# A change to a kernel

A Trainium2 kernel in raw Bass. Each change is traced through the code before it is run; then its result is given, and at the end why.

## The inputs

From the reference program:

~~~python
D_MODEL = 1024
BATCH = 1
SEQ = 256
DEPTH = 2
DEC_BATCH = 1
DEC_SEQ = 32
PAST_LEN = 512
CHUNK = 64
N_A = DEPTH // 2
N_B = DEPTH - N_A
HEAD_DIM = 64
N_HEADS = D_MODEL // HEAD_DIM
DECAY_LORA = 64
AAA_LORA = 64
GATE_LORA = 128
N_GROUPS = 4
EXP_PER_GROUP = 4
N_EXPERTS = N_GROUPS * EXP_PER_GROUP
EXP_HIDDEN = 256
TOP_K_INNER = 2
Q_BLOCK = 128
FORGET_BIAS = 2.0
ALPHA = (2.0 * DEPTH) ** 0.25
BETA = (8.0 * DEPTH) ** -0.25
LN_EPS = 1e-5
GN_EPS = 64e-5
F32 = jnp.float32
kernel_name = 'yoco_rwkv7_fox_hmoe_step'
~~~

The reference program's inputs, by name, type and shape:

~~~text
x_prompt: float32 [1, 256, 1024]
x_sample: float32 [1, 32, 1024]
state_shift: float32 [1, 1, 1024]
state_wkv: float32 [1, 1, 16, 64, 64]
cache_k: float32 [1, 512, 16, 64]
cache_v: float32 [1, 512, 16, 64]
cache_logf: float32 [1, 512, 16]
c_prompt: float32 [1, 1024]
c_sample: float32 [1, 1024]
ada_w: float32 [2, 1024, 6144]
ada_b: float32 [2, 6144]
ln_g: float32 [2, 2, 1024]
ln_b: float32 [2, 2, 1024]
a_mu: float32 [1, 6, 1024]
a_w_rkv: float32 [1, 3, 1024, 1024]
a_w0: float32 [1, 1024]
a_w1: float32 [1, 1024, 64]
a_w2: float32 [1, 64, 1024]
a_a0: float32 [1, 1024]
a_a1: float32 [1, 1024, 64]
a_a2: float32 [1, 64, 1024]
a_g1: float32 [1, 1024, 128]
a_g2: float32 [1, 128, 1024]
a_k_k: float32 [1, 1024]
a_k_a: float32 [1, 1024]
a_r_k: float32 [1, 16, 64]
a_lnx_g: float32 [1, 1024]
a_lnx_b: float32 [1, 1024]
a_w_o: float32 [1, 1024, 1024]
kv_w: float32 [1024, 2048]
f_w: float32 [1024, 16]
f_b: float32 [16]
b_wq: float32 [1, 1024, 1024]
b_wo: float32 [1, 1024, 1024]
rg_w: float32 [2, 1024, 4]
rg_b: float32 [2, 4]
re_w: float32 [2, 1024, 16]
re_b: float32 [2, 16]
exp_wg: float32 [2, 16, 1024, 256]
exp_wu: float32 [2, 16, 1024, 256]
exp_wd: float32 [2, 16, 256, 1024]
~~~

## The kernel

This version passes the check below. Parts that the changes do not touch are left out, as marked.

~~~python
from contextlib import ExitStack
import concourse.bass as bass
import numpy as np
from concourse import mybir
F32 = mybir.dt.float32
I32 = mybir.dt.int32
ALU = mybir.AluOpType
ACT = mybir.ActivationFunctionType
AX = mybir.AxisListType.X
P = 128
D, KT = 1024, 8
TP, TS = 256, 32
T = TP + TS
NTT = 3
TOK = (128, 128, 32)
# ... lines 16 to 18 left out
NG, EPG, NE = 4, 4, 16
FH = 256
C = 64
TROWS = 384
JMAX = 8
# ... lines 24 to 29 stand in the diff
ACOL = KT * T
GC = 2 * T
NGRP = 4
WCOL = KT * 512
ECOL = KT * 512 + 2 * D
NSLOT = 4
ADA_SLOTS = 24
ADA_TURN = 4
ADA_TURNS = ADA_SLOTS // ADA_TURN
# ... lines 39 to 41 left out
VEC = {n: i * KT for i, n in enumerate(
# ... lines 43 to 57 left out
class Chain:
    def __init__(self, eng, sem):
        self.eng, self.sem, self.base, self.k, self.turn, self.per = eng, sem, 0, 0, None, 0
    def did(self, ins):
        self.k += 1
        return ins.then_inc(self.sem, 1)
    def settle(self):
        at = self.base + self.k
        self.eng.wait_ge(self.sem, at if self.turn is None else self.turn * self.per + at)
    def link(self, ins):
        self.did(ins)
        self.settle()
    def until(self, mark):
        self.eng.wait_ge(self.sem, self.base + mark)
    def enter(self, turn, per):
        self.base, self.k, self.turn, self.per = self.base + self.k, 0, turn, per
# ... lines 74 to 106 left out
        self.at = {}
# ... lines 108 to 124 left out
    before, last = {}, {}
    for job, b0 in BANK.items():
        banks = range(b0, b0 + (2 if job[:-1] == "KR" else 1))
        before[job] = sorted({last[b] for b in banks if b in last})
# ... lines 129 to 163 left out
    before, last = {}, {}
    for job, b0 in ABANK.items():
        banks = range(b0, b0 + (2 if job[:-1] in ("S", "SS", "ST") else 1))
        before[job] = sorted({last[b] for b in banks if b in last})
# ... lines 168 to 171 left out
def build(nc, I, O):
    ctx = ExitStack()
    with ctx:
# ... lines 175 to 184 left out
        ring = sb("ring", [P, 2 * WCOL])
# ... lines 186 to 188 left out
        TBL = sb("TBL", [P, NE * 4], I32)
        IDXJ = [sb(f"IDXJ{b}", [P, 4], I32) for b in range(2)]
        JI = [sb(f"JI{i}", [1, 28], I32) for i in range(2)]
# ... lines 192 to 198 left out
        arena = sb("arena", [P, ARENA])
        ps = ctx.enter_context(nc.psum_tensor("ps", [P, 8, 512], F32))
# ... lines 201 to 204 left out
        def cut(a, n):
            assert a + n <= ARENA, (a, n, ARENA)
            return arena[:, a:a + n]
        def act_flat(i):
            return cut(i * ACOL, ACOL)
        def acts(i):
            return act_flat(i).rearrange("p (k t) -> p k t", k=KT)
# ... lines 212 to 214 left out
        def co(name, rows=P, cols=P):
            return con[0:rows, CONST[name]:CONST[name] + cols]
        ident, ones = co("ident"), co("ones")
# ... lines 218 to 233 left out
        zsum_, ssum, lnm2 = (lnw[:, i * T:(i + 1) * T] for i in range(3))
        lnmu, lnr = zsum_, ssum
# ... lines 236 to 242 left out
        at = [10 * ACOL]
        def take(n):
            at[0] += n
            return cut(at[0] - n, n)
# ... lines 247 to 268 left out
        stP = [pairs(take(512)) for _ in range(2)]
        assert at[0] <= ARENA - 512
        def wkv_tokens(i):
            return (TP, TS) if i == 0 else ((i - 1) * C, C)
# ... lines 273 to 276 left out
        at = [7 * ACOL]
        vt = take(2 * D).rearrange("p (j d) -> p j d", j=2)
        vtS = take(D)
        Pp = [[take(384) for _ in range(2)] for _ in range(2)]
        PT = [[take(384) for _ in range(2)] for _ in range(2)]
        Ps, PsT, PsT5 = ([take(n) for _ in range(2)] for n in (NKEY, 512, 128))
        CK, CV = ([take(1024) for _ in range(2)] for _ in range(2))
        sm = take(32)
        nF = take(T)
        nFS = take(NKEY)
# ... lines 287 to 300 stand in the diff
        at = [5 * ACOL]
        RT = take(16 * NTT * 16).rearrange("p (a b) -> p a b", a=16)
        JT = take(8 * JMAX * 16).rearrange("p (a b) -> p a b", a=8)
        LG = take(NTT * 20).rearrange("p (i n) -> p i n", i=NTT)
        lgf = take(T)[0:20]
        assert at[0] <= 6 * ACOL
        at = [2 * ACOL]
        xselT = [take(512) for _ in range(2)]
# ... lines 309 to 314 stand in the diff
                return cut((6 * ACOL, 6 * ACOL + WCOL, 3 * ACOL, 11 * ACOL)[j], WCOL)
            if turn == 3:
                return er[0][:, 0:WCOL] if j == ADA_TURN - 1 else cut(ARENA - 512 - NSLOT * ECOL + j * WCOL, WCOL)
# ... lines 318 to 324 stand in the diff
            lora2_done lora2_act kk_sq norm_mm norm_root bc_mm kk_ready ka_ready decay_ready pre_ready prod_ready norm_inv bonus_mm bonus_done
# ... lines 326 to 332 stand in the diff
            o_ydve o_scat o_over z_in0 z_in1 zsum zt_mm zt_free
            fw_in attn_small f_mm f_act f_neg f_scan nf_ready kv_out logf_out g_in0 g_in1 att_mm att_dve att_act
            out_done o_free passed dve_ch act_ch pool_ch""".split()
# ... lines 336 to 339 left out
        def constant(eng):
            eng.sem_inc(s["passed"], 1)
        def further(eng, layer):
            n = eng.value_load(JI[layer][0:1, 24:25], min_val=0, max_val=JMAX // 2)
            before = eng.value_load(JI[0][0:1, 24:25], min_val=0, max_val=JMAX // 2) if layer else 0
            return n, before
        @block.sync
        def _(sp):
            sp.dma_start(vec[:], I["vecs"]).then_inc(s["consts_in"], 16)
            sp.dma_start(con[:], I["consts"]).then_inc(s["consts_in"], 16)
            sp.dma_start(small[:], I["small"]).then_inc(s["consts_in"], 16)
            sp.dma_start(act_flat(A_X), I["x"]).then_inc(s["x_in"], 16)
            def weights(slot, j):
                sp.dma_start(wslot[j].rearrange("p k n -> p (k n)"),
                             I["w"][bass.ds(slot, 1)].rearrange("a p n -> p (a n)")).then_inc(wready[j], 16)
# ... lines 355 to 357 left out
            def ada_weights(turn, j):
                sp.dma_start(ada_buf(turn, j), I["w"][turn * ADA_TURN + j]).then_inc(s[f"ada_in{j}"], 16)
# ... lines 360 to 363 left out
            sp.dma_start(lw, I["lora"]).then_inc(s["lora_in"], 16)
# ... lines 365 to 367 left out
            for turn in (1, 2):
                for j in range(ADA_TURN):
                    if turn > 1 or j:
                        sp.wait_ge(s["ada_done"], turn * ADA_TURN + j)
                    ada_weights(turn, j)
            sp.wait_ge(s["ada_done"], 3 * ADA_TURN)
# ... lines 374 to 381 left out
            def gate_up_dma(e, layer):
                sp.dma_start(er[e % NSLOT][:, 0:WCOL], I["experts"][e + layer * NE][:, 0:WCOL])\
                    .then_inc(s[f"e_in{e % NSLOT}"], 16)
            def down_dma(e, layer):
                sp.dma_start(er[e % NSLOT][:, WCOL:ECOL], I["experts"][e + layer * NE][:, WCOL:ECOL])\
                    .then_inc(s[f"e_dn{e % NSLOT}"], 16)
            def moe_loads(layer):
                sp.dma_start(rw[:], I["rw"][layer]).then_inc(s["rw_in"], 16)
# ... lines 390 to 400 left out
                for e in range(NSLOT, NE):
                    sp.wait_ge(s["gu_mm"], layer * NE + e - NSLOT + 1)
                    gate_up_dma(e, layer)
                    sp.wait_ge(s["dn_mm"], layer * NE + e - NSLOT + 1)
# ... lines 405 to 407 left out
                with sp.If(np_ > 0):
                    with sp.Fori(0, np_) as j:
                        sp.wait_ge(s["o_dn"], (before + j) * 2 + AHEAD)
                        for b in range(2):
                            sp.wait_ge(s["dn_mm"], (layer + 1) * NE - NSLOT + 1 + b)
# ... lines 413 to 426 stand in the diff
            for piece in range(4 * ADA_TURN, ADA_SLOTS):
                if piece > 4 * ADA_TURN:
                    sp.wait_ge(s["ada_done"], piece)
                ada_weights(piece // ADA_TURN, piece % ADA_TURN)
            half(7, 0)
            sp.wait_ge(s["ada_done"], ADA_SLOTS)
            moe_loads(1)
            sp.wait_ge(s["x_ready"], 4 * KT)
# ... lines 435 to 442 left out
        def _(pe):
            mm = nc.tensor.matmul
# ... lines 445 to 463 left out
            def ada_slot(turn, j):
                pe.wait_ge(s[f"ada_in{j}"], 16 * (turn + 1))
                if turn in (2, 4, 5) and j == 0:
                    pe.wait_ge(s["mod_ready"], turn * ADA_TURN)
                if turn == 4 and j == 0:
                    pe.wait_ge(s["f_neg"], 1)
                buf = ada_buf(turn, j)
                w = buf.rearrange("p (k q n) -> p k q n", k=2, q=4)
                for k in range(2):
                    for q in range(4):
                        last = mm(ps[32 * q:32 * q + 32, ADA_BANK[turn], :], c2[:, 2 * j + k, :], w[:, k, q, :],
                                  start=j == 0 and k == 0, stop=j == ADA_TURN - 1 and k == 1)
                last.then_inc(s["ada_done"], 1)
            def ada_columns(turn):
                pe.wait_ge(s["ada_rows"], turn + 1)
                if turn:
                    pe.wait_ge(s["mod_ready"], turn * ADA_TURN)
# ... lines 481 to 526 left out
            project(0, mixed(0), ready=lambda k: pe.wait_ge(s["mix_ready"], k + 1))
# ... lines 528 to 658 left out
            for k in range(KT):
# ... lines 660 to 662 left out
                mm(ps[:, k % 4, 0:T], co("bones"), acts(A_A)[:, k, :], start=True, stop=True)\
                    .then_inc(s["bonus_mm"], 1)
            pe.wait_ge(s["bonus_done"], KT)
            for k in range(KT):
                if k >= 4:
                    pe.wait_ge(s["gn_cent"], k - 3)
                mm(ps[:, k % 4, 0:T], co("bmean"), acts(A_Y)[:, k, :], start=True, stop=True)\
# ... lines 670 to 672 left out
            for k in range(KT):
                if k >= 4:
                    pe.wait_ge(s["gn_rstd"], k - 3)
                mm(ps[:, k % 4, 0:T], co("bmean"), acts(A_A)[:, k, :], start=True, stop=True)\
# ... lines 677 to 692 stand in the diff
                for k in range(KT):
                    pe.wait_ge(s["h_ready"], H0 + 2 * KT * layer + k + 1)
                    pe.wait_ge(s["hs_ready"], KT * layer + k + 1)
                    last = mm(ps[0:20, 0, 0:T], r[:, k, :], Hh[:, k, :], start=k == 0, stop=k == KT - 1)
                last.then_inc(s["lg_mm"], 1)
                pe.wait_ge(s["lg_act"], layer + 1)
                for i, n in enumerate(TOK):
                    last = tr(ps[0:n, 1, i * 20:(i + 1) * 20], lgf[:, i * P:i * P + n], 20)
                last.then_inc(s["lg_t"], 1)
                for i, n in enumerate(TOK):
# ... lines 703 to 708 left out
                mask = RT[:, 8, :].rearrange("p (i e) -> p i e", i=3)
                for i, n in enumerate(TOK):
                    o = ps[:, 0, i * 16:(i + 1) * 16]
                    for i2 in range(i):
                        mm(o, ones, mask[:, i2, :], start=i2 == 0, stop=False)
# ... lines 714 to 733 stand in the diff
                    return last
                def gate_up(slot, b):
                    for k in range(KT):
                        o = k % 4 * P + k // 4 * C
                        for j in range(2):
                            last = mm(ps[64 * j:64 * j + 64, 2 + b, 0:256], xselT[b][:, o:o + C],
# ... lines 740 to 743 left out
                def down(slot, b):
                    for f in range(2):
                        for n in range(2):
                            last = mm(ps[64 * n:64 * n + 64, 4 + b, :], hidT[b][:, f * C:(f + 1) * C],
# ... lines 748 to 750 left out
                def step_t(e):
                    pe.wait_ge(s[f"gath{e % NSLOT}"], 16 * (layer * NE // NSLOT + e // NSLOT + 1))
                    rows_in(xsel[e % NSLOT], e % 2).then_inc(s["xt_mm"], 1)
                def step_u(e):
                    pe.wait_ge(s[f"e_in{e % NSLOT}"], 16 * (layer * NE // NSLOT + e // NSLOT + 1))
                    pe.wait_ge(s["xt_act"], n0 + e + 1)
                    gate_up(e % NSLOT, e % 2).then_inc(s["gu_mm"], 1)
# ... lines 758 to 760 left out
                def step_d(e):
                    pe.wait_ge(s["ht2_ready"], n0 + e + 1)
                    pe.wait_ge(s[f"e_dn{e % NSLOT}"], 16 * (layer * NE // NSLOT + e // NSLOT + 1))
                    if n0 + e >= 2:
                        pe.wait_ge(s["y_dve"], n0 + e - 1 + AHEAD)
                    down(e % NSLOT, e % 2).then_inc(s["dn_mm"], 1)
                step_t(0)
                for e in range(NE):
# ... lines 769 to 774 stand in the diff
                step_d(NE - 1)
                pe.wait_ge(s["jobs_ready"], layer + 1)
                np_, base = further(pe, layer)
                with pe.If(np_ > 0):
                    with pe.Fori(0, np_) as j:
# ... lines 780 to 790 left out
                        pe.wait_ge(s["y_dve"], (layer + 1) * NE + AHEAD)
                        pe.wait_ge(s["o_ydve"], n * 2 + AHEAD)
                        for b in range(2):
# ... lines 794 to 802 stand in the diff
                        pe.wait_ge(s["zsum"], 2 * layer + k // 4 + 1)
                    if c >= 4:
                        pe.wait_ge(s["zt_free"], c - 3)
# ... lines 806 to 818 stand in the diff
            fwv = fw.rearrange("p (k n) -> p k n", k=KT)
            for k in range(KT):
                last = mm(ps[0:80, 7, 0:T], fwv[:, k, :], X[:, k, :], start=k == 0, stop=k == KT - 1)
# ... lines 822 to 824 left out
            Q, Kf, Vf = acts(A_Q), acts(A_KO), acts(A_VO)
            n16 = (slice(0, 16), slice(64, 80))
            def attend(job):
# ... lines 828 to 831 left out
                if name[:3] == "ada":
                    ada_slot(t, int(name[3]))
# ... lines 834 to 935 left out
        def _(dve):
            V = nc.vector
            ch = Chain(dve, s["dve_ch"])
            did, settle, link = ch.did, ch.settle, ch.link
# ... lines 940 to 972 left out
            dve.wait_ge(s["mod_ready"], ADA_TURN)
# ... lines 974 to 976 left out
            dve.sem_inc(s["mod_go"], 1)
# ... lines 978 to 1007 left out
            dve.sem_inc(s["decay_ready"], 1)
# ... lines 1009 to 1021 left out
            for k in range(KT):
# ... lines 1023 to 1025 left out
                dve.sem_inc(s["kk_ready"], 1)
                did(V.tensor_tensor(B[:, k, :], KK[:, k, :], A[:, k, :], ALU.mult))
            settle()
            dve.sem_inc(s["pre_ready"], 1)
            def chunk_mask(name):
                return bc(con[:, CHUNK[name]:CHUNK[name] + 64], 1, [P, KT, 64])
            def wkv(job):
                name, i = job[:-1], int(job[-1])
                if name == "mod":
                    parts(i)
                    if i == 2:
                        dve.wait_ge(s["mod_ready"], 3 * ADA_TURN)
# ... lines 1038 to 1055 left out
                elif name in ("D", "E16", "E32"):
                    made("L")
                    out, mask = {"D": ("Da", "d16"), "E16": ("E16", "e16"), "E32": ("E32", "e32")}[name]
# ... lines 1059 to 1080 left out
                elif name in ("KQ", "RK"):
# ... lines 1082 to 1084 left out
                    a, mask = {"KQ": (0, "up64"), "RK": (1, "upi64")}[name]
# ... lines 1086 to 1111 left out
            dve.sem_inc(s["prod_ready"], 1)
            for k in range(KT):
# ... lines 1114 to 1116 left out
                dve.sem_inc(s["bonus_done"], 1)
                did(V.tensor_scalar(K[:, k, :], K[:, k, :], v("lnx_b", k), None, ALU.add))
            for k in range(KT):
                dve.wait_ge(s["gn_mean"], k + 1)
                did(V.tensor_tensor(Y[:, k, :], Y[:, k, :], ps[:, k % 4, 0:T], ALU.subtract))
                settle()
                dve.sem_inc(s["gn_cent"], 1)
            mark = {}
            for i in range(KT + 2):
                for step, k in enumerate((i, i - 1, i - 2)):
# ... lines 1127 to 1131 left out
                    elif step == 1:
                        ch.until(mark[0, k])
                        did(V.scalar_tensor_tensor(Y[:, k, :], Y[:, k, :], v("lnx_g", k), K[:, k, :],
                                                   ALU.mult, ALU.add))
                    else:
                        ch.until(mark[1, k])
# ... lines 1138 to 1156 stand in the diff
                                                   Z[:, k, a:b], ALU.mult, ALU.add))
                    settle()
                    dve.sem_inc(freed, 1)
# ... lines 1160 to 1165 stand in the diff
                dve.wait_ge(s["ln_mu"], n + 1)
                dve.wait_ge(s["ln_sq"], KT * (n + 1))
                for k in range(2):
                    center(k)
                dve.wait_ge(s["ln_m2"], n + 1)
                dve.wait_ge(s["ln_var"], n + 1)
                link(V.scalar_tensor_tensor(lnr, ps[:, 5, 0:T], LN_EPS, lnm2, ALU.add, ALU.subtract))
# ... lines 1173 to 1190 stand in the diff
                did(V.tensor_copy(L3[0:TS, 2, :], ps[0:TS, 1, 40:60]))
                settle()
                gl = L3[:, :, 0:NG]
                def row(i, n):
                    return RT[:, i, 0:NTT * n].rearrange("p (i n) -> p i n", i=NTT)
                def col(i, j):
                    return RT[:, i, NTT * j:NTT * (j + 1)]
                def b3(x, n):
                    return bc(x, 2, [P, NTT, n])
                def first_max(vals, n, mx, eq, out, cn, vm):
                    link(V.tensor_reduce(mx, vals, AX, ALU.max))
                    link(V.tensor_tensor(eq, vals, b3(mx, n), ALU.is_equal))
                    link(V.tensor_tensor(eq, eq, bc(cn, 1, [P, NTT, n]), ALU.mult))
# ... lines 1204 to 1208 left out
                mask, posE, pr = row(8, NE), row(9, NE), row(10, NE)
                first_max(gl, NG, gmax, eq4, gsel, c4, vm)
                link(V.tensor_tensor(ex, gl, b3(gmax, NG), ALU.subtract))
                dve.sem_inc(s["rt_exp_in"], 1)
# ... lines 1213 to 1222 left out
                dve.sem_inc(s["rt_exp_in"], 1)
                link(V.tensor_tensor(mask, oh1, oh2, ALU.add))
                dve.sem_inc(s["mask_ready"], 1)
# ... lines 1226 to 1232 left out
                val = VAL[:].rearrange("p (i e c) -> p i e c", i=NTT, e=NE)
# ... lines 1234 to 1240 left out
                link(V.scalar_tensor_tensor(place, ps[:, 0, 0:48].rearrange("p (i e) -> p i e", i=NTT), 1.0, mask,
                                            ALU.add, ALU.mult))
                def select(g):
                    if 4 * layer + g >= 2:
                        dve.wait_ge(s["sel_mm"], 4 * layer + g - 1)
                    n4 = [P, NTT, 4, C]
                    V.tensor_tensor(SEL[g % 2].rearrange("p (i e j) -> p i e j", i=NTT, e=4),
# ... lines 1248 to 1270 stand in the diff
                    dve.wait_ge(s["tbl_scat"], 96)
                for r, (oh, w) in enumerate(((oh1, w1), (oh2, w2_))):
                    link(V.tensor_tensor(pr, oh, posE, ALU.mult))
                    link(V.tensor_reduce(dm, pr, AX, ALU.add))
# ... lines 1275 to 1277 left out
                    settle()
                dve.sem_inc(s["ent_ready"], 1)
                cnt = JT[0:1, 7, 0:16]
                J = [JT[0:1, i, 0:16] for i in range(3)]
                link(V.tensor_scalar(J[0], cnt, float(C), None, ALU.is_gt))
                for n in range(2, 5):
                    link(V.scalar_tensor_tensor(J[0], cnt, float(n * C), J[0], ALU.is_gt, ALU.add))
                link(V.tensor_tensor_scan(J[1], ones[0:1, 0:16], J[0], 0.0, ALU.mult, ALU.add))
                link(V.tensor_tensor(J[2], J[1], J[0], ALU.subtract))
# ... lines 1287 to 1306 left out
                dve.sem_inc(s["jobs_ready"], 1)
# ... lines 1308 to 1320 left out
                def step_d(e):
                    dve.wait_ge(s["dn_mm"], n0 + e + 1)
                    if n0 + e >= NSLOT:
                        dve.wait_ge(s[f"z_scat{e % NSLOT}"], 16 * ((n0 + e) // NSLOT))
                    weighted(e % 2, ysel[e % NSLOT], TBL[:, 4 * e + 2:4 * e + 3]).then_inc(s["y_dve"], 1)
                for e in range(NE):
                    step_u(e)
# ... lines 1328 to 1333 stand in the diff
                    with dve.Fori(0, np_) as j:
                        n = base + j
                        for b in range(2):
                            dve.wait_ge(s["o_silu"], n * 2 + b + 1)
# ... lines 1338 to 1346 left out
                for h in range(2):
                    c = slice(h * 512, (h + 1) * 512)
                    dve.wait_ge(s[f"z_in{h}"], 48 * (layer + 1))
# ... lines 1350 to 1352 left out
                    dve.sem_inc(s["zsum"], 1)
# ... lines 1354 to 1359 left out
            dve.wait_ge(s["mod_ready"], 4 * ADA_TURN)
            one_more((1, 1))
            dve.sem_inc(s["mod_go"], 1)
            dve.wait_ge(s["f_mm"], 1)
            link(V.tensor_scalar(lft[0][0:80, :], ps[0:80, 7, 0:T], small[0:80, 0:1], None, ALU.add))
            dve.sem_inc(s["f_neg"], 1)
            dve.wait_ge(s["f_act"], 1)
            link(V.scalar_tensor_tensor(lfo[0:80, :], lft[0][0:80, :], 0.0, lft[1][0:80, :], ALU.min, ALU.subtract))
            dve.sem_inc(s["f_scan"], 1)
# ... lines 1369 to 1380 left out
            dve.sem_inc(s["nf_ready"], 1)
# ... lines 1382 to 1438 left out
        def _(act):
            Ac = nc.scalar.activation
            ch = Chain(act, s["act_ch"])
            did, settle, link = ch.did, ch.settle, ch.link
            act.wait_ge(s["consts_in"], 48)
            Ac(csig[:], vec[:, VEC_C:VEC_C + 2 * KT], ACT.Sigmoid).then_inc(s["csig_done"], 1)
            def rows_of(turn):
                if turn:
                    act.wait_ge(s["ada_t"], turn + AHEAD)
                act.wait_ge(s["ada_done"], (turn + 1) * ADA_TURN)
# ... lines 1449 to 1543 left out
            def layer_norm(n):
                Z, layer = acts(ZB[n]), n // 2
                for k in range(KT):
                    act.wait_ge(s["z_ready"], KT * n + k + 1)
                    Ac(acts(SQB[n])[:, k, :], Z[:, k, :], ACT.Square).then_inc(s["ln_sq"], 1)
                act.wait_ge(s["ln_mean"], n + 1)
                Ac(lnmu, ps[:, 4, 0:T], ACT.Copy).then_inc(s["ln_mu"], 1)
                act.wait_ge(s["ln_mu"], n + 1)
                Ac(lnm2, lnmu, ACT.Square).then_inc(s["ln_m2"], 1)
                act.wait_ge(s["ln_inv"], n + 1)
                Ac(lnr, lnr, ACT.Sqrt).then_inc(s["ln_rstd"], 1)
                for k in range(KT):
                    act.wait_ge(s["u_ready"], KT * n + k + 1)
                    if n % 2:
                        Ac(X[:, k, :], Z[:, k, :], ACT.Identity, scale=v(f"g{layer}1", k), bias=v(f"b{layer}1", k))\
                            .then_inc(s["x_ready"], 1)
# ... lines 1560 to 1562 left out
            def moe(layer):
# ... lines 1564 to 1578 left out
                Ac(RT[:, 15, 21:24], RT[:, 15, 18:21], ACT.Exp).then_inc(s["rt_exp_out"], 1)
# ... lines 1580 to 1608 left out
                for i in range(NSLOT):
                    act.wait_ge(s[f"z_scat{i}"], 16 * (n0 + NE) // NSLOT)
                zr = zbuf[layer].rearrange("(r t h) d -> t r h d", r=2, h=2)
                for h in range(2):
                    for i, n in enumerate(TOK):
                        act.dma_start(zin[0:n, i, :, h * 512:(h + 1) * 512], zr[i * P:i * P + n, :, h, :])\
                            .then_inc(s[f"z_in{h}"], 16)
# ... lines 1616 to 1625 left out
            act.wait_ge(s["x_ready"], 2 * KT)
# ... lines 1627 to 1632 left out
            Ac(lft[1][0:80, :], lft[1][0:80, :], ACT.Ln, bias=ones[0:80, 0:1]).then_inc(s["f_act"], 1)
# ... lines 1634 to 1699 left out
        def _(pool):
            Pl = nc.gpsimd
            for n in ONE_AHEAD:
                pool.sem_inc(s[n], AHEAD)
            Pl.dma_start(ENT[:], I["ent"]).then_inc(s["tbl_fill"], 16)
            for layer in range(2):
                Pl.dma_start(tbl[layer], I["tbl0"]).then_inc(s["tbl_fill"], 16)
# ... lines 1707 to 1712 left out
            def wkv(job):
# ... lines 1714 to 1718 left out
                elif name == "kx":
                    pool.wait_ge(s["wkv_dve"], DVE_TURN.after(i, "bx"))
                    ins = Pl.tensor_tensor(B["kx"][:, :, 0:n], acts(A_K)[:, :, t0:t0 + n], B["kx"][:, :, 0:n], ALU.mult)
                elif name == "rx":
                    pool.wait_ge(s["wkv_act"], ACT_TURN.after(i, "e3"))
                    ins = Pl.tensor_tensor(B["rx"][:, :, 0:n], acts(A_R)[:, :, t0:t0 + n], B["rx"][:, :, 0:n], ALU.mult)
                else:
                    pool.wait_ge(s["wkv_dve"], DVE_TURN.after(i, "D"))
                    ins = Pl.tensor_tensor(B["X"], B["Da"], bc64(con[:, CHUNK["id64"]:CHUNK["id64"] + 64]), ALU.add)
# ... lines 1728 to 1731 left out
            Pl.dma_start(stS.rearrange("p k n -> p (k n)"), I["state"]).then_inc(s["st_in"], 16)
            for job in WKV_POOL:
                wkv(job)
            for n, i in (("swkv", 0), ("pwkv", 4)):
                pool.wait_ge(s["wkv_dve"], DVE_TURN.after(i, "S"))
                Pl.dma_start(O[n], state_out(i).rearrange("p k n -> p (k n)")).then_inc(s["st_out"], 16)
# ... lines 1738 to 1747 stand in the diff
                    pool.wait_ge(s["u_ready"], KT * n + k + 1)
                    Pl.tensor_scalar(Hh[:, k, TP:T], Z[:, k, TP:T], folded(layer, 0, k, 1), folded(layer, 1, k, 1),
                                     ALU.mult, ALU.add).then_inc(s["hs_ready"], 1)
                for k in range(KT):
                    Pl.tensor_scalar(X[:, k, :], Z[:, k, :], v(f"g{layer}0", k), v(f"b{layer}0", k), ALU.mult, ALU.add)\
                        .then_inc(s["x_ready"], 1)
            def moe(layer):
                def places():
                    pool.wait_ge(s["tbl_fill"], 48)
                    pool.wait_ge(s["ent_ready"], layer + 1)
                    for r in range(2):
                        for i, n in enumerate(TOK):
                            Pl.indirect_dma_start(out=tbl[layer],
# ... lines 1761 to 1765 left out
                def gather(x, idx, done):
                    Pl.indirect_dma_start(out=x, out_offset=None, in_=hbuf[layer],
                                          in_offset=bass.IndirectOffsetOnAxis(ap=idx, axis=0),
                                          bounds_check=2 * T - 1, oob_is_err=False).then_inc(done, 16)
                def scatter(y, idx, done):
                    Pl.indirect_dma_start(out=zbuf[layer],
                                          out_offset=bass.IndirectOffsetOnAxis(ap=idx, axis=0),
                                          in_=y, in_offset=None,
                                          bounds_check=4 * T - 1, oob_is_err=False).then_inc(done, 16)
                n0 = layer * NE
                def fetch(e):
                    if e >= NSLOT:
                        pool.wait_ge(s["xt_mm"], n0 + e - NSLOT + 1)
                    gather(xsel[e % NSLOT], TBL[:, 4 * e:4 * e + 1], s[f"gath{e % NSLOT}"])
                def send(e):
                    pool.wait_ge(s["y_dve"], n0 + e + 1 + AHEAD)
                    scatter(ysel[e % NSLOT], TBL[:, 4 * e + 1:4 * e + 2], s[f"z_scat{e % NSLOT}"])
                def fetch_jobs(j, n):
                    for b in range(2):
                        row = pool.value_load(JI[layer][0:1, bass.ds(j * 2 + (12 + b), 1)], min_val=0,
                                              max_val=NE * TROWS - C)
                        for h in range(2):
                            Pl.dma_start(IDXJ[b][64 * h:64 * h + 64], tbl[layer][bass.ds(row, C), 4 * h:4 * h + 4])\
                                .then_inc(s["oidx"], 16)
                    pool.wait_ge(s["oidx"], n * 64 + 64 * (layer + 1))
                    constant(pool)
# ... lines 1792 to 1804 stand in the diff
                    if e == 2:
                        pool.wait_ge(s["tbl_scat"], 96 * (layer + 1))
                        pool.wait_ge(s["jobs_ready"], layer + 1)
# ... lines 1808 to 1813 stand in the diff
                    with pool.Fori(0, np_) as j:
                        n = base + j
                        for b in range(2):
# ... lines 1817 to 1820 left out
                        pool.sem_inc(s["o_free"], 1)
                        fetch_jobs(j + 1, n + 1)
                for b in range(2):
                    pool.wait_ge(s[f"o_gath{b}"], (np_ + base) * 16 + 16 * (layer + 1))
# ... lines 1825 to 1830 stand in the diff
            for g in range(NGRP):
                if g >= 2:
                    pool.wait_ge(s["att_mm"], APE_TURN.after(g - 2, "SO"))
                for dst, src in ((CK, "ck"), (CV, "cv")):
                    Pl.dma_start(dst[g % 2], I[src][g]).then_inc(s[f"g_in{g % 2}"], 16)
# ... lines 1836 to 1838 left out
def kernel(x_prompt, x_sample, state_shift, state_wkv, cache_k, cache_v, cache_logf, c_prompt,
# ... lines 1840 to 1845 left out
    def fm(a):
        a = np_(a).reshape(-1, D)
# ... lines 1848 to 1935 left out
    arrays, I = {}, {}
    for n, a in A.items():
# ... lines 1938 to 1941 left out
        I[n] = nc.dram_tensor("in_" + n, a.shape, mybir.dt.from_np(a.dtype), kind="ExternalInput").ap()
# ... lines 1943 to 1957 left out
~~~

## The check

Each version is built for the chip and then run in the instruction-level simulator with its race detector on. The run must end, and the outputs must be finite and agree with the reference within bounds. A version can fail by a data race, a semaphore race, a deadlock, NaN or inf, wrong values, a read of memory that it has not written, or a refusal by the build. The simulator fills memory that was never written with NaN and refuses most reads of bytes that still belong to an earlier tile. The race detector takes semaphore waits and drains, with what follows from them, as order. Queue order serves between TensorE's matmuls and transposes, except in the row-tile case below; on another engine it does not order a compute instruction's write after an earlier compute instruction's read, whatever the distance. It also counts as data races, when nothing orders them, two engines on one PSUM bank and 32-partition quadrant, reads included; two matmuls from different row tiles of one tiling mode into one bank and quadrant; and two Pool instructions in which different Q7 cores both read or both write the same 16 partitions, the cores being counted from each operand's start partition. A wait on an engine's compute instruction covers its earlier compute instructions. Most reads of SBUF or PSUM bytes last written under another tensor's name are refused, padding included.

## Change 1, to the kernel above

~~~diff
--- before.py
+++ after.py
@@ -24,6 +24,7 @@
 NO_ROW = 4000
 BIG = 1e30
 AHEAD = 1
+OWN = 5
 ALPHA = 4.0 ** 0.25
 DECAY = float(np.exp(-0.5))
 LN_EPS, GN_EPS = 1e-5, 64e-5
@@ -287,14 +288,13 @@
         clf, lfo = take(PAST), take(T)
         lft = [take(T) for _ in range(3)]
         assert at[0] <= 14 * ACOL
-        fw = cut(2 * ACOL + 6 * D, KT * 80)
         A_Q, A_KO, A_VO, A_O = 4, 3, 5, 1
         er = [cut(ARENA - 512 - (s + 1) * ECOL, ECOL) for s in range(NSLOT)]
         assert ARENA - 512 - NSLOT * ECOL >= 6 * ACOL and ARENA - 512 - ECOL >= 14 * ACOL
+        fw = er[0][:, WCOL:WCOL + KT * 80]
         ewgu = [e[:, 0:WCOL].rearrange("p (k n) -> p k n", k=KT) for e in er]
         ewd = [e[:, WCOL:ECOL].rearrange("p (f n) -> p f n", f=2) for e in er]
-        at = [2 * ACOL]
-        SEL = [take(NTT * 4 * C) for _ in range(2)]
+        at = [2 * ACOL + 2 * NTT * 4 * C]
         htok = take(3 * D).rearrange("p (i d) -> p i d", i=3)
         at = [2 * ACOL]
         zin = take(6 * D).rearrange("p (i r d) -> p i r d", i=3, r=2)
@@ -309,6 +309,7 @@
         ysel = [take(512) for _ in range(NSLOT)]
         yselJ = [take(512) for _ in range(2)]
         hsil, hid, hidT = ([take(P) for _ in range(2)] for _ in range(3))
+        SEL = [take(NTT * 4 * C) for _ in range(2)]
         assert at[0] <= 5 * ACOL
         def ada_buf(turn, j):
             if turn == 0:
@@ -318,7 +319,7 @@
             return ring[:, 0:WCOL] if turn < 3 else er[0][:, 0:WCOL]
         xsel = [ring[:, WCOL + n * 512:WCOL + (n + 1) * 512] for n in range(NSLOT)]
         xselJ = [ring[:, WCOL + n * 512:WCOL + (n + 1) * 512] for n in range(NSLOT, NSLOT + 2)]
-        ZB, SQB = (4, 5, 4, 5), (5, 1, 5, 1)
+        ZB, SQB = (4, 5, 4, 5), (3, 1, 3, 1)
         names = """consts_in x_in lora_in rw_in wready0 wready1
             ada_in0 ada_in1 ada_in2 ada_in3 mod_go xx_edge ada_done ada_rows ada_t csil_ready
             csig_done mod_ready h_ready mix_ready tile_done tile_free shift_out lora1_done lora1_act
@@ -326,7 +327,7 @@
             st_in st_out
             wkv_mm wkv_dve wkv_act wkv_pool
             gn_mean gn_cent gn_sq gn_var gn_rstd yo_ready
-            z_ready ln_sum ln_ssum ln_sq ln_mean ln_mu ln_m2 ln_var ln_inv ln_rstd u_ready x_ready hs_ready
+            z_ready ln_sum ln_ssum ln_cent ln_sq ln_mean ln_mu ln_m2 ln_var ln_inv ln_rstd u_ready x_ready hs_ready
             lg_mm lg_act lg_t ht_mm ht_evac hbuf_out rt_exp_in rt_exp_out mask_ready pos_mm
             jobs_ready ent_ready tbl_fill tbl_scat sel_ready sel_mm tbl_ready cnt_mm e_in0 e_in1 e_in2 e_in3 e_dn0 e_dn1 e_dn2 e_dn3 gath0 gath1 gath2 gath3 xt_mm gu_mm silu_done
             xt_act hid_ready ht2_mm ht2_ready dn_mm y_dve z_scat0 z_scat1 z_scat2 z_scat3 o_in0 o_in1 oidx o_gath0 o_gath1 o_xt_mm o_xta o_gu o_silu o_hid o_ht_mm o_ht o_dn
@@ -413,14 +414,13 @@
                             ej = sp.value_load(JI[layer][0:1, bass.ds(j * 2 + b, 1)], min_val=0, max_val=NE - 1)
                             expert_dma(b, ej, layer, s[f"o_in{b}"])
             moe_loads(0)
+            for h in range(2):
+                sp.wait_ge(s[f"z_in{h}"], 48)
             half(4, 0)
-            sp.wait_ge(s["dn_mm"], NE)
-            for j in range(ADA_TURN - 1):
-                ada_weights(3, j)
-            sp.wait_ge(s["zsum"], 2)
             sp.wait_ge(s["o_over"], 2)
             half(4, 1)
-            ada_weights(3, ADA_TURN - 1)
+            for j in range(ADA_TURN):
+                ada_weights(3, j)
             for n in range(10, 14):
                 half(n // 2, n % 2)
             sp.wait_ge(s["tile_done"], 48)
@@ -677,16 +677,20 @@
                     .then_inc(s["gn_var"], 1)
             project(3, lambda k: acts(A_KK)[:, k, :], ready=lambda k: pe.wait_ge(s["yo_ready"], k + 1))
             def layer_norm(n):
+                if n % 2:
+                    add_squares(n, KT - 2)
                 pe.wait_ge(s["ln_sum"], n + 1)
                 mm(ps[:, 4, 0:T], co("mean"), zsum_, start=True, stop=False)
                 pe.wait_ge(s["z_ready"], KT * (n + 1))
                 mm(ps[:, 4, 0:T], co("mean"), acts(ZB[n])[:, KT - 1, :], start=False, stop=True)\
                     .then_inc(s["ln_mean"], 1)
-                pe.wait_ge(s["ln_ssum"], n + 1)
-                mm(ps[:, 5, 0:T], co("mean"), ssum, start=True, stop=False)
-                pe.wait_ge(s["ln_sq"], KT * (n + 1))
-                mm(ps[:, 5, 0:T], co("mean"), acts(SQB[n])[:, KT - 1, :], start=False, stop=True)\
-                    .then_inc(s["ln_var"], 1)
+                if not n % 2:
+                    pe.wait_ge(s["ln_ssum"], n // 2 + 1)
+                    mm(ps[:, 5, 0:T], co("mean"), ssum, start=True, stop=False)
+                add_squares(n, KT - 1).then_inc(s["ln_var"], 1)
+            def add_squares(n, k):
+                pe.wait_ge(s["ln_sq"], KT * n + k + 1)
+                return mm(ps[:, 5, 0:T], co("mean"), acts(SQB[n])[:, k, :], start=k == 0, stop=k == KT - 1)
             def moe(layer):
                 pe.wait_ge(s["rw_in"], 16 * (layer + 1))
                 r = rw[:].rearrange("p (k n) -> p k n", k=KT)
@@ -714,20 +718,22 @@
                     last = mm(o, co("up")[0:n, :], mask[0:n, i, :], start=i == 0, stop=True)
                 last.then_inc(s["pos_mm"], 1)
                 pe.wait_ge(s["ht_evac"], 6 * (layer + 1))
-                for i, n in enumerate(TOK):
-                    last = mm(ps[:, 6, 448:464], ones[0:n, :], mask[0:n, i, :], start=i == 0, stop=i == 2)
-                last.then_inc(s["cnt_mm"], 1)
                 val = VAL[:].rearrange("p (i e c) -> p i e c", i=NTT, e=NE)
-                for g in range(4):
+                def tables(g):
                     pe.wait_ge(s["sel_ready"], 4 * layer + g + 1)
                     sel = SEL[g % 2].rearrange("p (i e j) -> p i e j", i=NTT, e=4)
                     for e4 in range(4):
                         e = 4 * g + e4
                         for i, n in enumerate(TOK):
                             for r in HALF:
-                                last = mm(ps[r, 6 if g == 0 else 7, 4 * e:4 * e + 3], sel[0:n, i, e4, :],
+                                last = mm(ps[r, 6 + g % 2, 4 * e:4 * e + 3], sel[0:n, i, e4, :],
                                           val[0:n, i, e, :], start=i == 0, stop=i == 2)
                     last.then_inc(s["sel_mm"], 1)
+                tables(0)
+                for i, n in enumerate(TOK):
+                    last = mm(ps[:, 7, 448:464], ones[0:n, :], mask[0:n, i, :], start=i == 0, stop=i == 2)
+                last.then_inc(s["cnt_mm"], 1)
+                tables(1)
                 def rows_in(x, b):
                     for q in range(4):
                         last = tr(ps[:, b, q * P:(q + 1) * P], x[:, q * P:(q + 1) * P], P)
@@ -769,6 +775,8 @@
                     if e + 1 < NE:
                         step_t(e + 1)
                     step_u(e)
+                    if e < 2:
+                        tables(2 + e)
                     if e:
                         step_d(e - 1)
                     step_h(e)
@@ -794,9 +802,6 @@
                             pe.wait_ge(s["o_ht"], n * 2 + b + 1)
                             down(b, b).then_inc(s["o_dn"], 1)
                     pe.wait_ge(s["o_ydve"], (np_ + base) * 2 + AHEAD)
-                if layer == 0:
-                    for j in range(ADA_TURN - 1):
-                        ada_slot(3, j)
                 for k in range(KT):
                     c = layer * KT + k
                     if k % 4 == 0:
@@ -806,13 +811,15 @@
                     for i, n in enumerate(TOK):
                         last = tr(ps[:, k % 4, i * P:i * P + n], zin[0:n, i, 0, k * P:(k + 1) * P], n)
                     last.then_inc(s["zt_mm"], 1)
+                    if k > 1:
+                        add_squares(2 * layer + 1, k - 2)
             layer_norm(0)
             moe(0)
             layer_norm(1)
             def last_of_turn(tile):
-                if tile == 2:
-                    ada_slot(3, ADA_TURN - 1)
-                if tile == 3:
+                if tile < ADA_TURN:
+                    ada_slot(3, tile)
+                if tile == 4:
                     ada_columns(3)
             project(4, lambda k: X[:, k, :], ready=lambda k: pe.wait_ge(s["x_ready"], KT + k + 1), then=last_of_turn)
             pe.wait_ge(s["fw_in"], 16)
@@ -1138,19 +1145,19 @@
                         V.tensor_tensor(KK[:, k, :], Y[:, k, :], G[:, k, :], ALU.mult).then_inc(s["yo_ready"], 1)
                     mark[step, k] = ch.k
             def scaled_x(n):
+                if n:
+                    dve.wait_ge(s["x_ready"], KT * n)
                 link(V.tensor_scalar(act_flat(ZB[n]), act_flat(A_X), ALPHA, None, ALU.mult))
             def residual(n, layer, comp, tiles, freed, first):
                 Z = acts(ZB[n])
                 if not n % 2:
                     scaled_x(n)
                 for k in range(KT):
-                    if k == 2:
-                        did(V.tensor_tensor(zsum_, Z[:, 0, :], Z[:, 1, :], ALU.add))
-                    elif k > 2:
-                        did(V.tensor_tensor(zsum_, zsum_, Z[:, k - 1, :], ALU.add))
-                    if k == KT - 1:
-                        settle()
-                        dve.sem_inc(s["ln_sum"], 1)
+                    if k > 1 and not n % 2:
+                        did(V.tensor_tensor(zsum_, Z[:, 0, :] if k == 2 else zsum_, Z[:, k - 1, :], ALU.add))
+                        if k == KT - 1:
+                            settle()
+                            dve.sem_inc(s["ln_sum"], 1)
                     dve.wait_ge(tiles, first + k + 1)
                     for st, (a, b) in enumerate(STREAMS):
                         did(V.scalar_tensor_tensor(Z[:, k, a:b], ps[:, k % 4, a:b], m(layer, comp, k, st),
@@ -1160,6 +1167,10 @@
                     dve.sem_inc(s["z_ready"], 1)
             def layer_norm(n):
                 Z, cent = acts(ZB[n]), []
+                if not n % 2:
+                    dve.wait_ge(s["ln_sq"], KT * n + 1)
+                    for x in (LG, RT, JI[n // 2][:]):
+                        did(V.memset(x, 0))
                 def center(k):
                     did(V.tensor_tensor(Z[:, k, :], Z[:, k, :], lnmu, ALU.subtract))
                     cent.append(ch.k)
@@ -1173,18 +1184,17 @@
                 link(V.tensor_scalar(lnr, lnr, LN_EPS, None, ALU.max))
                 V.reciprocal(lnr, lnr).then_inc(s["ln_inv"], 1)
                 for k in range(KT):
-                    if k + 2 < KT:
+                    if k + 2 < OWN:
                         center(k + 2)
-                    ch.until(cent[k])
                     if k == 0:
                         dve.wait_ge(s["ln_rstd"], n + 1)
+                    if k < OWN:
+                        ch.until(cent[k])
+                    else:
+                        dve.wait_ge(s["ln_cent"], (KT - OWN) * n + k - OWN + 1)
                     V.tensor_tensor(Z[:, k, :], Z[:, k, :], lnr, ALU.mult).then_inc(s["u_ready"], 1)
-                dve.wait_ge(s["x_ready"], KT * (n + 1))
             def moe(layer):
                 L3 = LG
-                did(V.memset(LG, 0.0))
-                did(V.memset(RT, 0.0))
-                did(V.memset(JI[layer][:], 0))
                 settle()
                 dve.wait_ge(s["lg_t"], layer + 1)
                 did(V.tensor_copy(L3[:, 0:2, :], ps[:, 1, 0:40].rearrange("p (i n) -> p i n", i=2)))
@@ -1248,23 +1258,24 @@
                                     place[:, :, 4 * g:4 * g + 4].unsqueeze(3).to_broadcast(n4),
                                     slots1.unsqueeze(1).unsqueeze(1).to_broadcast(n4), ALU.is_equal)\
                         .then_inc(s["sel_ready"], 1)
-                def table(g, a, b):
-                    dve.wait_ge(s["sel_mm"], 4 * layer + g)
-                    t4, p4 = (x.rearrange("p (e c) -> p e c", c=4)[:, a:b, :]
-                              for x in (TBL[:], ps[:, 6 if a == 0 else 7, 0:64]))
+                def table(g):
+                    dve.wait_ge(s["sel_mm"], 4 * layer + g + 1)
+                    t4, p4 = (x.rearrange("p (e c) -> p e c", c=4)[:, 4 * g:4 * g + 4, :]
+                              for x in (TBL[:], ps[:, 6 + g % 2, 0:64]))
                     did(V.tensor_scalar(t4[:, :, 0:2], p4[:, :, 0:2], norow, None, ALU.add))
                     did(V.tensor_copy(t4[:, :, 2].bitcast(F32), p4[:, :, 2]))
                     settle()
                     dve.sem_inc(s["tbl_ready"], 1)
+                dve.wait_ge(s["x_ready"], KT * (2 * layer + 1))
                 select(0)
                 select(1)
-                table(1, 0, 4)
+                table(0)
                 select(2)
+                table(1)
                 select(3)
                 link(V.tensor_tensor(posE, place, bc(cE, 1, [P, NTT, NE]), ALU.add))
-                table(4, 4, NE)
                 dve.wait_ge(s["cnt_mm"], layer + 1)
-                did(V.tensor_copy(JT[0:1, 7, 0:16], ps[0:1, 6, 448:464]))
+                did(V.tensor_copy(JT[0:1, 7, 0:16], ps[0:1, 7, 448:464]))
                 settle()
                 ent = ENT[:].rearrange("p (i r w) -> p i r w", i=3, r=2)
                 if layer:
@@ -1328,6 +1339,8 @@
                     if e:
                         step_d(e - 1)
                     step_h(e)
+                    if e < 2:
+                        table(2 + e)
                 step_d(NE - 1)
                 np_, base = further(dve, layer)
                 with dve.If(np_ > 0):
@@ -1738,10 +1751,15 @@
             ch = Chain(pool, s["pool_ch"])
             def layer_norm(n):
                 Z, Q, layer = acts(ZB[n]), acts(SQB[n]), n // 2
+                total, x, ready, done = (zsum_, Z, "z_ready", "ln_sum") if n % 2 else (ssum, Q, "ln_sq", "ln_ssum")
                 for k in range(1, KT - 1):
-                    pool.wait_ge(s["ln_sq"], KT * n + k + 1)
-                    ch.link(Pl.tensor_tensor(ssum, Q[:, 0, :] if k == 1 else ssum, Q[:, k, :], ALU.add))
-                pool.sem_inc(s["ln_ssum"], 1)
+                    pool.wait_ge(s[ready], KT * n + k + 1)
+                    ch.link(Pl.tensor_tensor(total, x[:, 0, :] if k == 1 else total, x[:, k, :], ALU.add))
+                pool.sem_inc(s[done], 1)
+                pool.wait_ge(s["ln_mu"], n + 1)
+                pool.wait_ge(s["ln_sq"], KT * (n + 1))
+                for k in range(OWN, KT):
+                    Pl.tensor_tensor(Z[:, k, :], Z[:, k, :], lnmu, ALU.subtract).then_inc(s["ln_cent"], 1)
                 if n % 2:
                     return
                 for k in range(KT):
@@ -1792,13 +1810,11 @@
                     for b in range(2):
                         gather(xselJ[b], IDXJ[b][:, 0:1], s[f"o_gath{b}"])
                 pool.wait_ge(s["hbuf_out"], 48 * (layer + 1))
-                pool.wait_ge(s["tbl_ready"], 2 * layer + 1)
+                pool.wait_ge(s["tbl_ready"], 4 * layer + 1)
                 for e in range(NSLOT):
                     fetch(e)
                 places()
-                if layer == 0:
-                    Pl.dma_start(fw, I["fw"]).then_inc(s["fw_in"], 16)
-                pool.wait_ge(s["tbl_ready"], 2 * layer + 2)
+                pool.wait_ge(s["tbl_ready"], 4 * layer + 2)
                 for e in range(NSLOT, NSLOT + 2):
                     fetch(e)
                 for e in range(NE):
@@ -1808,6 +1824,8 @@
                         np_, base = further(pool, layer)
                         fetch_jobs(0, base)
                     if e + NSLOT + 2 < NE:
+                        if (e + NSLOT + 2) % 4 == 0:
+                            pool.wait_ge(s["tbl_ready"], 4 * layer + (e + NSLOT + 2) // 4 + 1)
                         fetch(e + NSLOT + 2)
                     send(e)
                 with pool.If(np_ > 0):
@@ -1825,6 +1843,7 @@
                     pool.sem_inc(s["o_over"], 1)
             layer_norm(0)
             moe(0)
+            Pl.dma_start(fw, I["fw"]).then_inc(s["fw_in"], 16)
             layer_norm(1)
             pool.wait_ge(s["x_ready"], 2 * KT)
             Pl.dma_start(clf[0:16, :], I["clf"]).then_inc(s["attn_small"], 16)
~~~

### Trace

1. The diff, in its order.
   - `OWN = 5` is new.
   - `fw` moves to `er[0][:, WCOL:WCOL + KT*80]`. `SEL` moves behind `hidT`, and `htok` keeps its start.
   - `SQB` becomes (3,1,3,1), and semaphore `ln_cent` is new.
   - SP: `half(4, 0)` now waits on `z_in0/1`. All four `ada_weights(3, j)` follow `half(4, 1)`, and the `dn_mm` and `zsum` waits go.
   - PE: odd norms sum squares in bank 5 through `add_squares`. `tables(g)` uses bank 6+g%2, with the count in bank 7. `tables(2)` and `tables(3)` enter the expert loop. `ada_slot(3, j)` for j=0..2 moves from before the `zt` loop into `last_of_turn`.
   - DVE: memsets move, `scaled_x` takes the `x_ready` wait, centring is shared with Pool, and `table(g)` goes one group at a time.
   - Pool: odd norms sum `zsum_`, tiles 5..7 are centred, `fw` is loaded after `moe(0)`, and `tbl_ready` waits become finer.

2. Space. ACOL = 8·288 = 2304, WCOL = 4096, ECOL = 6144. From 2·ACOL = 4608: `xselT` to 5632, `ysel` to 7680, `yselJ` to 8704, the six P-wide tiles to 9472, `SEL` to 11008. The assert allows 11520. `htok` is 6144..9216, clear of `SEL`.

3. Does `SEL` (9472..11008) overwrite Z of norm 0, acts(4) = 9216..11520? `select(0)` comes after `dve.wait_ge(s["x_ready"], KT * (2 * layer + 1))`, so 8 and then 24: Pool's X reads, and its hs reads before them, are done. PE takes `h_ready` before `lg_t`, which DVE awaits. Closed by those two waits.

4. Are the memsets of LG and RT in region 5 early? At n=0 the squares have moved to region 3 and Z is region 4. The residual has waited for all eight tiles. `moe` still has `settle()` before use. Closed.

5. Norm sums. Even n: `ssum` starts bank 5 and square 7 stops it. Odd n: the `zt` loop adds k=0..5 for loop k=2..7, `layer_norm` adds 6 and then 7; start is at 0 only. Pool's `zsum_` covers Z[0..6], and PE adds Z[7]. `ln_sum` rises to 1 (DVE), 2 (Pool), 3 (DVE), 4 (Pool); each Pool turn needs `z_ready`, which lies behind the DVE increment, so each Pool increment is ordered after the DVE one before it.

6. Centring. DVE centres k=0,1 and then 2,3,4; Pool centres 5,6,7 after `ln_mu` and all `ln_sq`. DVE waits `ln_cent` 1..3 for n=0 and 10..12 for n=3, matching three increments a norm. Pool's later write of `zsum_`, the same bytes as `lnmu`, follows `u_ready`, behind both engines' reads.

7. Tables. `tables(2)` rewrites bank 6 after `sel_ready` 4l+3, issued after the settled `table(0)`. `tables(3)` rewrites bank 7 after `select(3)`, which comes before the DVE count copy from bank 7. Which wait puts that copy first? PE runs `step_h(0)` before `tables(3)`; its body is left out, as are its PSUM columns. No finding can be based on it. Pool's `tbl_ready` waits at e=2 (4l+3) and e=6 (4l+4) meet four increments a layer, and DVE reaches `table(2)` without any send from Pool, so no cycle shows.

8. `fw` lands in the down half of `er[0]`. Pool's last `send` needs `y_dve` of expert 15, behind every ordinary `dn_mm`. Turn 3's j=3 buffer is `er[0][:, 0:WCOL]`, disjoint. Layer 1's reload follows `ada_done` 24, and `ada_slot(4, 0)` needs `f_neg`, which follows PE's reading of `fw`. The overflow-job lines are partly left out.

9. Turn 3 buffers j=0..2 are `cut(ARENA - 512 - NSLOT * ECOL + j * WCOL, WCOL)`. Call the start S. The assert gives S ≥ 6·ACOL = 13824. At the least value j=2 is 22016..26112 and the three cover 13824..26112. Before the change PE read them ahead of the `zt` loop, hence before norm 1. They are now read at tiles 0..2 of `project(4, ...)`, whose operand waits on `x_ready` up to 16.

10. What else is in those columns at that time? From 7·ACOL = 16128: `vt` to 18176, `vtS` to 19200, `Pp` to 20736, `PT` to 22272. With NKEY = 512+32 = 544, `Ps` ends at 23360, `PsT` at 24384, `PsT5` at 24640. `CK` is then 24640..26688 and `CV` 26688..28736. `CK[0]` (24640..25664) lies within j=2, and `CK[1]` overlaps its end. NKEY's line is left out, but the assert of 14·ACOL = 32256 against a total of 31264 leaves room for at most 330 more; `CK` would then start at or below 25300, still under 26112. A larger ARENA moves j=0..2 upward: the span S..S+12288 misses `CK` and `CV` only if S is at least about 28736, an ARENA of some 53800 words per partition, over the 208 KiB (53248 words) that the Trainium skill's SBUF page gives as usable.

11. Is the `CK` load ordered after the ada use? Pool runs `layer_norm(1)`, `pool.wait_ge(s["x_ready"], 2 * KT)`, the `clf` load, then `for g in range(NGRP)` with a wait only `if g >= 2`. For g=0 and 1 it issues `Pl.dma_start(dst[g % 2], I[src][g])` at once. `x_ready` = 16 is ACT finishing X of norm 1. PE reads j=2 later, after tile 2 of the projection, and nothing in Pool's chain waits on `ada_done`, `ada_rows` or `tile_done`. Formerly the norm's own chain passed through PE after the ada matmuls; that order is gone.

12. Nor is SP's load of j=2 ordered before Pool's load. SP issues it after `z_in`, `o_over` and `half(4, 1)`, and signals only `ada_in2`, which PE awaits at tile 2. The skill's DMA page says DMAs on the shared engines are ordered only by waiting on a completion semaphore. Two DMA writes, and a DMA write against a PE read, are unordered on the same bytes.

13. Weighing. The norm, table and `SEL` moves, as far as traced, close on the printed waits, apart from the hidden `step_h`. The first two `CK` loads conflict with turn 3's weights on every schedule, since no wait joins them. The run is forecast to stop on a data race around `ada_buf(3, 2)` and `CK`; altered modulation values would be the consequence if it went on.

Verdict before the run: it fails with a data race (chance of passing: 7 in 100).

### Result

The version failed with a data race.

~~~text
RaceCondition: Single-core race (core 0)
WRITE(arena) without proper synchronization with prior op WRITE(arena) that updates ada_in2 to 64, but this WRITE only waited on ada_in2 >= 48. Both are SDMA packets (numbered per (queue, engine) ring, over the whole run, in the order their producers registered them): prior is packets on HWDGE queue of SP (qSPDynamicHW) engines 0,1,2,3,4,5,6,7,8,9,10,11,12,13,14,15 (#64 on engine 0); current is packets on SWDGE queue 0 (qPoolDynamic) engines 0,1,2,3,4,5,6,7,8,9,10,11,12,13,14,15 (#60 on engine 0): different DMA queues, and nothing but a waited semaphore orders packets across queues. Remedy: wa [cut]
Prior Instruction I-225 :  SP DMACopy out=[dt.float32@arena_set+22272:[[39168, 128], [1, 4096]]] in=[dt.float32@in_w_set+7340032:[[4096, 128], [1, 4096]]] queue=qSPDynamicHW mode=Copy oob_is_err=True cce_op=AluOpType.bypass single_packet=False ant_dge_precooked=True  update:S[ada_in2]+=16
Current Instruction I-9043 :  PL DMACopy out=[dt.float32@arena_set+24640:[[39168, 128], [1, 1024]]] in=[dt.float32@in_ck_set:[[1024, 128], [1, 1024]]] queue=qPoolDynamic mode=Copy oob_is_err=True cce_op=AluOpType.bypass single_packet=False ant_dge_precooked=False  update:S[g_in0]+=16
~~~

## Trying a fix

Steps 10 to 12 found this. `ada_in2` at 64 marks turn 3's j=2 load on SP, columns 22272..26368; Pool's `CK[0]` load starts at 24640 and had only 48 behind it. A Pool wait for `ada_done` 16 supplies both that load and PE's reads, for `CK[1]` too.

~~~diff
--- before.py
+++ after.py
@@ -1848,4 +1848,5 @@
             pool.wait_ge(s["x_ready"], 2 * KT)
             Pl.dma_start(clf[0:16, :], I["clf"]).then_inc(s["attn_small"], 16)
+            pool.wait_ge(s["ada_done"], 4 * ADA_TURN)
             for g in range(NGRP):
                 if g >= 2:
~~~

PE raises `ada_done` to 16 after `ada_slot(3, 3)`, having awaited every turn 3 load, so both `CK` loads follow the writes and the reads. The `clf` load stays ahead of the wait, and PE reaches tile 3 of `project(4, ...)` without the group loads, so no cycle shows. What remains open is hidden: the PSUM columns of `step_h`, where ACT reads turn 3's rows, and any use of region 6 beside j=0. Chance of passing: 77 in 100.

The patched version passed the check.

The run confirms that the wait for `ada_done` 16 closes the race; it was not a run on a chip. The patch cures the fault. It gives up an overlap: the first two `CV` loads, from 26688, wait too, although j=2 ends at 26368. A wait for 15, the third matmul group of turn 3, would already cover `ada_slot(3, 2)`; that count was not run.

## Why change 1 failed

The rule is the message's: `nothing but a waited semaphore orders packets across queues`. In the kernel before the change `ada_slot(3, j)` for j=0..2 stood before the `zt` transposes, so norm 1's `x_ready` already implied that those weights had landed and been read. Pool's wait for `x_ready` was protection enough only for that reason.

A chip could be harmed too: by the Trainium skill's DMA page, a load on one queue comes after the landing of a load on another queue only through a wait for that load's completion, and cache rows may replace weights before PE reads them. That outcome is not run.

The trace in hindsight. The forecast was right, and steps 10 to 12 decided it. The message gives ARENA = 39168, so S = 39168 - 512 - 24576 = 14080; step 9 had only the bound 13824. It also confirms `CK` at 24640, so step 10's NKEY of 544, from a left-out line, agrees. Step 7's doubt about the count in bank 7 against `tables(3)` rested on the left-out `step_h`; the patched version keeps those lines, so the check does not object. Step 12's DMA write against PE read is closed in the patched version by `ada_done`.

To carry over. When the reads of a buffer move later past the event that another engine or queue relies on, recheck every later write to those bytes, by DMA or by an engine, and whether its waits still imply both the earlier load's completion and the moved reads.
